# Loading the input activations already transposed from the host, with the row-major copy fetched later for the norm statistics

A Trainium2 kernel in Tile, reviewed for correctness before it was run.

## The reference

~~~python
import math
import jax, jax.numpy as jnp
from jax import lax
import numpy as np
D_MODEL = 2048
BATCH = 1
SEQ = 256
DEPTH = 1
MIX_WIDTH = D_MODEL // 2
N_BRANCHES = 3
EPS = 1e-6
CHUNK = 128
GM_WIDTH = MIX_WIDTH
GM_GROUP_CH = 128
GM_GROUPS = GM_WIDTH // GM_GROUP_CH
S5_WIDTH = MIX_WIDTH
S5_GROUP_CH = 16
S5_GROUPS = S5_WIDTH // S5_GROUP_CH
S5_STATE = 64
DT_MIN = 1e-3
DT_MAX = 1e-1
SB_WIDTH = MIX_WIDTH
SB_HEAD_DIM = 128
SB_HEADS = SB_WIDTH // SB_HEAD_DIM
SB_BLOCK = 128
PROJ_COLS = 2 * GM_WIDTH + S5_WIDTH + 3 * SB_WIDTH + N_BRANCHES * D_MODEL
D_FF = 4 * D_MODEL
kernel_name = "hybrid_gated_gmlp_s5_stickbreak"
def rmsnorm(x, g):
    xf = x.astype(jnp.float32)
    y = xf * lax.rsqrt(jnp.mean(xf * xf, axis=-1, keepdims=True) + EPS)
    return (y * g.astype(jnp.float32)).astype(x.dtype)
def gmlp_mixer(uv, norm_g, w_s, b_s):
    bsz, seq, _ = uv.shape
    z = jax.nn.gelu(uv)
    u, v = jnp.split(z, 2, axis=-1)
    v = rmsnorm(v, norm_g)
    v = v.reshape(bsz, seq // CHUNK, CHUNK, GM_GROUPS, GM_GROUP_CH)
    w = jnp.tril(w_s)
    mixed = jnp.einsum('gts,bcsgh->bctgh', w, v) + jnp.transpose(b_s)[None, None, :, :, None]
    return u * mixed.reshape(bsz, seq, GM_WIDTH)
def s5_mixer(xin, lam_re, lam_im, log_dt, b_re, b_im, c_re, c_im, d, w_glu, b_glu):
    f32 = jnp.float32
    bsz, seq, _ = xin.shape
    u = xin.astype(f32).reshape(bsz, seq, S5_GROUPS, S5_GROUP_CH)
    lam_re = lam_re.astype(f32)
    lam_im = lam_im.astype(f32)
    b_re = b_re.astype(f32)
    b_im = b_im.astype(f32)
    dt = jnp.exp(log_dt.astype(f32))[:, None]
    mag = jnp.exp(lam_re * dt)
    ab_re = mag * jnp.cos(lam_im * dt)
    ab_im = mag * jnp.sin(lam_im * dt)
    den = lam_re * lam_re + lam_im * lam_im
    n_re = ab_re - 1.0
    n_im = ab_im
    k_re = (n_re * lam_re + n_im * lam_im) / den
    k_im = (n_im * lam_re - n_re * lam_im) / den
    bb_re = k_re[..., None] * b_re - k_im[..., None] * b_im
    bb_im = k_re[..., None] * b_im + k_im[..., None] * b_re
    bu_re = jnp.einsum('blgh,gph->blgp', u, bb_re)
    bu_im = jnp.einsum('blgh,gph->blgp', u, bb_im)
    a_re = jnp.broadcast_to(ab_re, bu_re.shape)
    a_im = jnp.broadcast_to(ab_im, bu_im.shape)
    def combine(e_i, e_j):
        ar_i, ai_i, br_i, bi_i = e_i
        ar_j, ai_j, br_j, bi_j = e_j
        return (ar_j * ar_i - ai_j * ai_i,
                ar_j * ai_i + ai_j * ar_i,
                ar_j * br_i - ai_j * bi_i + br_j,
                ar_j * bi_i + ai_j * br_i + bi_j)
    _, _, s_re, s_im = lax.associative_scan(combine, (a_re, a_im, bu_re, bu_im), axis=1)
    y = (jnp.einsum('blgp,ghp->blgh', s_re, c_re.astype(f32))
         - jnp.einsum('blgp,ghp->blgh', s_im, c_im.astype(f32)))
    y = y.reshape(bsz, seq, S5_WIDTH) + d.astype(f32) * xin.astype(f32)
    g = jax.nn.gelu(y)
    out = g * jax.nn.sigmoid(g @ w_glu.astype(f32) + b_glu.astype(f32))
    return out.astype(xin.dtype)
def stick_breaking_attention(q, k, v):
    f32 = jnp.float32
    seq = q.shape[2]
    scale = SB_HEAD_DIM ** -0.5
    outs = []
    for blk in range(seq // SB_BLOCK):
        t0 = blk * SB_BLOCK
        t1 = t0 + SB_BLOCK
        qb = q[:, :, t0:t1].astype(f32)
        kb = k[:, :, :t1].astype(f32)
        vb = v[:, :, :t1].astype(f32)
        z = jnp.einsum('bhtd,bhsd->bhts', qb, kb) * scale
        mask = jnp.arange(t1)[None, :] < jnp.arange(t0, t1)[:, None]
        log_1m = jnp.where(mask, jax.nn.log_sigmoid(-z), 0.0)
        after = lax.cumsum(log_1m, axis=3, reverse=True) - log_1m
        w = jnp.where(mask, jnp.exp(jax.nn.log_sigmoid(z) + after), 0.0)
        outs.append(jnp.einsum('bhts,bhsd->bhtd', w, vb))
    return jnp.concatenate(outs, axis=2).astype(q.dtype)
def setup_inputs(seed: int = 0) -> dict:
    key = jax.random.key(seed)
    ks = jax.random.split(key, 32)
    def nrm(k, shape, scale):
        return jax.random.normal(k, shape, jnp.float32) * scale
    x = nrm(ks[0], (BATCH, SEQ, D_MODEL), 1.0)
    norm1_g = 1.0 + nrm(ks[1], (DEPTH, D_MODEL), 0.05)
    w_in = nrm(ks[2], (DEPTH, D_MODEL, PROJ_COLS), D_MODEL ** -0.5)
    b_gate = nrm(ks[3], (DEPTH, N_BRANCHES, D_MODEL), 0.1)
    gm_norm_g = 1.0 + nrm(ks[4], (DEPTH, GM_WIDTH), 0.05)
    gm_w_s = nrm(ks[5], (DEPTH, GM_GROUPS, CHUNK, CHUNK), CHUNK ** -0.5)
    gm_b_s = 1.0 + nrm(ks[6], (DEPTH, GM_GROUPS, CHUNK), 0.1)
    s5_lambda_re = -0.5 + nrm(ks[7], (DEPTH, S5_GROUPS, S5_STATE), 0.01)
    s5_lambda_im = (math.pi * jnp.arange(S5_STATE, dtype=jnp.float32))[None, None, :] \
        + nrm(ks[8], (DEPTH, S5_GROUPS, S5_STATE), 0.01)
    s5_log_dt = jax.random.uniform(ks[9], (DEPTH, S5_GROUPS), jnp.float32,
                                   math.log(DT_MIN), math.log(DT_MAX))
    s5_b_re = nrm(ks[10], (DEPTH, S5_GROUPS, S5_STATE, S5_GROUP_CH), (2 * S5_GROUP_CH) ** -0.5)
    s5_b_im = nrm(ks[11], (DEPTH, S5_GROUPS, S5_STATE, S5_GROUP_CH), (2 * S5_GROUP_CH) ** -0.5)
    s5_c_re = nrm(ks[12], (DEPTH, S5_GROUPS, S5_GROUP_CH, S5_STATE), (2 * S5_STATE) ** -0.5)
    s5_c_im = nrm(ks[13], (DEPTH, S5_GROUPS, S5_GROUP_CH, S5_STATE), (2 * S5_STATE) ** -0.5)
    s5_d = nrm(ks[14], (DEPTH, S5_WIDTH), 1.0)
    s5_w_glu = nrm(ks[15], (DEPTH, S5_WIDTH, S5_WIDTH), S5_WIDTH ** -0.5)
    s5_b_glu = nrm(ks[16], (DEPTH, S5_WIDTH), 0.02)
    w_branch = nrm(ks[17], (DEPTH, N_BRANCHES, MIX_WIDTH, D_MODEL), MIX_WIDTH ** -0.5)
    w_out = nrm(ks[18], (DEPTH, D_MODEL, D_MODEL), D_MODEL ** -0.5)
    norm2_g = 1.0 + nrm(ks[19], (DEPTH, D_MODEL), 0.05)
    w_mlp_in = nrm(ks[20], (DEPTH, D_MODEL, D_FF), D_MODEL ** -0.5)
    w_mlp_out = nrm(ks[21], (DEPTH, D_FF, D_MODEL), D_FF ** -0.5)
    final_g = 1.0 + nrm(ks[22], (D_MODEL,), 0.05)
    return {"x": x, "norm1_g": norm1_g, "w_in": w_in, "b_gate": b_gate,
            "gm_norm_g": gm_norm_g, "gm_w_s": gm_w_s, "gm_b_s": gm_b_s,
            "s5_lambda_re": s5_lambda_re, "s5_lambda_im": s5_lambda_im, "s5_log_dt": s5_log_dt,
            "s5_b_re": s5_b_re, "s5_b_im": s5_b_im, "s5_c_re": s5_c_re, "s5_c_im": s5_c_im,
            "s5_d": s5_d, "s5_w_glu": s5_w_glu, "s5_b_glu": s5_b_glu,
            "w_branch": w_branch, "w_out": w_out, "norm2_g": norm2_g,
            "w_mlp_in": w_mlp_in, "w_mlp_out": w_mlp_out, "final_g": final_g}
def reference(x, norm1_g, w_in, b_gate, gm_norm_g, gm_w_s, gm_b_s,
              s5_lambda_re, s5_lambda_im, s5_log_dt, s5_b_re, s5_b_im, s5_c_re, s5_c_im,
              s5_d, s5_w_glu, s5_b_glu, w_branch, w_out, norm2_g,
              w_mlp_in, w_mlp_out, final_g):
    bsz, seq, _ = x.shape
    o_a = 2 * GM_WIDTH
    o_b = o_a + S5_WIDTH
    o_c = o_b + 3 * SB_WIDTH
    for l in range(DEPTH):
        h = rmsnorm(x, norm1_g[l])
        proj = h @ w_in[l]
        uv = proj[..., :o_a]
        s5_in = proj[..., o_a:o_b]
        qkv = proj[..., o_b:o_c].reshape(bsz, seq, 3, SB_HEADS, SB_HEAD_DIM)
        qkv = jnp.transpose(qkv, (2, 0, 3, 1, 4))
        gates = jax.nn.sigmoid(proj[..., o_c:].reshape(bsz, seq, N_BRANCHES, D_MODEL) + b_gate[l])
        y_a = gmlp_mixer(uv, gm_norm_g[l], gm_w_s[l], gm_b_s[l])
        y_b = s5_mixer(s5_in, s5_lambda_re[l], s5_lambda_im[l], s5_log_dt[l],
                       s5_b_re[l], s5_b_im[l], s5_c_re[l], s5_c_im[l],
                       s5_d[l], s5_w_glu[l], s5_b_glu[l])
        y_c = stick_breaking_attention(qkv[0], qkv[1], qkv[2])
        y_c = jnp.transpose(y_c, (0, 2, 1, 3)).reshape(bsz, seq, SB_WIDTH)
        ys = jnp.stack([y_a, y_b, y_c], axis=2)
        br = jnp.einsum('blnw,nwd->blnd', ys, w_branch[l])
        merged = jnp.sum(gates * br, axis=2)
        x = x + merged @ w_out[l]
        h2 = rmsnorm(x, norm2_g[l])
        x = x + jnp.square(jax.nn.relu(h2 @ w_mlp_in[l])) @ w_mlp_out[l]
    return rmsnorm(x, final_g)
_drawn_inputs = setup_inputs
def setup_inputs(seed=0):
    import zlib
    import numpy as np
    out = dict(_drawn_inputs(seed))
    spreads = {}
    factors = {'gm_norm_g': 5.006,
     's5_lambda_re': 64.0,
     's5_lambda_im': 45.24,
     's5_log_dt': 45.616,
     's5_b_re': 63.56,
     's5_b_im': 63.864,
     's5_c_re': 63.32,
     's5_c_im': 63.056,
     's5_b_glu': 51.375}
    for name, (base, spread) in spreads.items():
        noise = np.random.default_rng([zlib.crc32(name.encode()), seed]).standard_normal(out[name].shape)
        drawn = base * np.exp(spread * noise) if base else spread * noise
        out[name] = __import__('jax').numpy.asarray(drawn.astype(out[name].dtype))
    for name, factor in factors.items():
        out[name] = (out[name] * factor).astype(out[name].dtype)
    return out
~~~

## The kernel before

This version passed the check below.

Parts that the change does not touch are left out, as marked.

~~~python
import math
from contextlib import ExitStack
import numpy as np
import concourse.bass as bass
import concourse.tile as tile
from concourse import mybir
from concourse._compat import with_exitstack
F32 = mybir.dt.float32
F32R = mybir.dt.float32r
I32 = mybir.dt.int32
AF = mybir.ActivationFunctionType
ALU = mybir.AluOpType
AX = mybir.AxisListType
P = 128
D = 2048
T = 256
NT = T // P
KT = D // P
MIX = 1024
MT = MIX // P
FF = 8192
NPAIR = 32
EPS = 1e-6
NACT = 32
NWARM = 6
NWARM2 = 3
NRAW = 4
MANUAL = [getattr(mybir.EngineType, n) for n in ("PE", "DVE", "Activation", "SP")]
UNIT_NS = 2560.0
NCRED = 2
MAGIC = 12582912.0
C_G1, C_G2, C_BG, C_GM, C_D, C_GLU = 0, 16, 32, 80, 88, 96
NCOLS = 104
class Split:
    def __init__(self, ctx, nkt, name):
        self.ctx, self.name = ctx, name
        self.t = [None] * (nkt // 2)
    def pair(self, i):
        if self.t[i] is None:
            self.t[i] = self.ctx.a4([P, 2, 2, T], F32R, f"{self.name}{i}")
        return self.t[i]
    def hi(self, kt):
        return self.pair(kt // 2)[:, kt % 2, 0, :]
    def lo(self, kt):
        return self.pair(kt // 2)[:, kt % 2, 1, :]
class Ctx:
    pass
class Metered:
    def __init__(self, eng):
        self.eng, self.spent = eng, 0.0
    def __getattr__(self, name):
        fn = getattr(self.eng, name)
        def call(*a, **kw):
            o = kw.get("out", a[0] if a else None)
            n = 1
            for d in o.shape[1:]:
                n *= d
            if name == "tensor_reduce":
                n = 16
            fast = name in ("tensor_scalar", "memset", "tensor_copy")
            self.spent += (180 if n <= 128 else 65) + n * (0.52 if fast else 1.042)
            return fn(*a, **kw)
        return call
@with_exitstack
def hybrid_trunk(
    ctx: ExitStack,
    tc: tile.TileContext,
    x: bass.AP,
    w_in: bass.AP,
    w_br: bass.AP,
    w_out: bass.AP,
    w_glu: bass.AP,
    w_m1: bass.AP,
    w_m2: bass.AP,
    cols: bass.AP,
    final_g: bass.AP,
    gm_ws: bass.AP,
    gm_bs: bass.AP,
    s5_par: bass.AP,
    s5_b: bass.AP,
    s5_c: bass.AP,
    out: bass.AP,
):
    nc = tc.nc
    V, S, G, PE = Metered(nc.vector), nc.scalar, nc.gpsimd, nc.tensor
    ctx.enter_context(tc.manual_schedule(engines=set(MANUAL)))
    const = ctx.enter_context(tc.tile_pool(name="const", bufs=1))
    acts = ctx.enter_context(tc.tile_pool(name="acts", bufs=NACT))
    wraw = ctx.enter_context(tc.tile_pool(name="wraw", bufs=NRAW))
    whi = ctx.enter_context(tc.tile_pool(name="whi", bufs=4))
    wlo = ctx.enter_context(tc.tile_pool(name="wlo", bufs=4))
    s5w = ctx.enter_context(tc.tile_pool(name="s5w", bufs=2))
    dram = ctx.enter_context(tc.tile_pool(name="dram", bufs=1, space=bass.MemoryType.DRAM))
    ps_mm = ctx.enter_context(tc.tile_pool(name="ps_mm", bufs=4, space=bass.MemoryType.PSUM))
    ps_sd = ctx.enter_context(tc.tile_pool(name="ps_sd", bufs=4, space=bass.MemoryType.PSUM))
    env = Ctx()
    def a4(shape, dt, name):
        return acts.tile(shape, dt, tag="a4", name=name)
    env.a4 = a4
    def cst(shape, name, dt=F32):
        return const.tile(shape, dt, tag=name, name=name)
    def t2k(shape, name):
        return s5w.tile(shape, F32, tag="t2k", name=name)
    def side(name):
        return ps_sd.tile([P, 512], F32, tag="sd", name=name)
    units = []
    def add_units(src, g, k0, k1):
        r = []
        for ku in range(k0, k1):
            r.append(len(units))
            units.append(src[g, ku])
        return r
    plan = []
    for kind, i, g in (("s5", 0, 4), ("s5", 1, 5), ("q", 0, 6), ("k", 0, 8), ("v", 0, 10),
                       ("q", 1, 7), ("k", 1, 9), ("v", 1, 11),
                       ("vg", 0, 2), ("vg", 1, 3), ("u", 0, 0), ("u", 1, 1)):
        plan.append((kind, i, add_units(w_in, g, 0, 8)))
    for d in range(4):
        for n in (2, 0):
            plan.append((f"gate{n}", d, add_units(w_in, 12 + 4 * n + d, 0, 8)))
            plan.append((f"br{n}", d, add_units(w_br[n], d, 0, 4)))
    for d in range(4):
        plan.append(("gate1", d, add_units(w_in, 12 + 4 + d, 0, 8)))
    for i in range(2):
        plan.append(("glu", i, add_units(w_glu, i, 0, 4)))
    for d in range(4):
        plan.append(("br1", d, add_units(w_br[1], d, 0, 4)))
    for i in range(4):
        plan.append(("out", i, add_units(w_out, i, 0, 8)))
    for q in range(4):
        for i in range(4):
            plan.append(("m1", (q, i), add_units(w_m1, 4 * q + i, 0, 8)))
        for i in range(4):
            plan.append(("m2", (q, i), add_units(w_m2, i, 8 * q, 8 * q + 8)))
    raws, loaded = [], {}
    def dma_to(n, parts=1):
        while len(raws) <= min(n, len(units) - 1):
            u = len(raws)
            raw = wraw.tile([P, 2, 512], F32, tag="raw", name=f"raw{u}")
            w = 2 // parts
            for k in range(0, 2, w):
                nc.sync.dma_start(raw[:, k:k + w, :], units[u][:, k:k + w, :])
            raws.append(raw)
    nconv = [0]
    def conv_to(n, parts=1):
        while nconv[0] <= min(n, len(units) - 1):
            u = nconv[0]
            dma_to(u)
            raw = raws[u]
            raws[u] = None
            if u >= len(units) - 4:
                hi, lo = (a4([P, 2, 512], F32R, f"{n_}{u}") for n_ in ("hi", "lo"))
            else:
                hi = whi.tile([P, 2, 512], F32R, tag="hi", name=f"hi{u}")
                lo = wlo.tile([P, 2, 512], F32R, tag="lo", name=f"lo{u}")
            w = 2 // parts
            for j in range(parts):
                k = slice(j * w, j * w + w)
                S.copy(hi[:, k, :], raw[:, k, :])
                V.tensor_sub(lo[:, k, :], raw[:, k, :], hi[:, k, :].bitcast(F32))
            loaded[u] = (hi, lo)
            nconv[0] += 1
    BAR = "bar"
    tasks = []
    credit = [0.0]
    def pump():
        credit[0] = min(credit[0] + UNIT_NS - V.spent, NCRED * UNIT_NS)
        V.spent = 0.0
        for ent in list(tasks):
            while credit[0] > V.spent:
                try:
                    c = next(ent[1])
                except StopIteration:
                    tasks.remove(ent)
                    break
                if c == BAR:
                    break
    def drain(name):
        for ent in list(tasks):
            if ent[0] == name:
                for _ in ent[1]:
# ... lines 182 to 187 left out
    def flush():
        due = [f for n, f in late if n <= slot[0]]
        late[:] = [e for e in late if e[0] > slot[0]]
        for f in due:
            f()
    def later(n, f):
        late.append((slot[0] + n, f))
    def begin_unit(u, lead):
        dma_to(u + 5)
        conv_to(u + lead)
        flush()
        return loaded.pop(u)
    def end_unit():
        pump()
        slot[0] += 1
    def run_T(us, src, evac, lead=3, mid=None, delay=1):
        ps = [ps_mm.tile([P, 2, T], F32, tag="mm", name=f"mm{us[0]}_{b}") for b in range(2)]
        nk = len(us)
        for i, u in enumerate(us):
            hi, lo = begin_unit(u, lead)
            for nb in range(4):
                po = ps[nb // 2][:, nb % 2, :]
                for k in range(2):
                    kt = 2 * i + k
                    wh = hi[:, k, nb * P:(nb + 1) * P]
                    PE.matmul(po, lhsT=wh, rhs=src.hi(kt), start=kt == 0 and nb % 2 == 0, stop=False)
                    PE.matmul(po, lhsT=wh, rhs=src.lo(kt), start=False, stop=False)
                if nb == 1 and mid is not None:
                    mid(i)
            for nb in range(4):
                po = ps[nb // 2][:, nb % 2, :]
                for k in range(2):
                    kt = 2 * i + k
                    PE.matmul(po, lhsT=lo[:, k, nb * P:(nb + 1) * P], rhs=src.hi(kt), start=False,
                              stop=kt == 2 * nk - 1 and nb % 2 == 1)
            if i == nk - 1:
                for b in range(2):
                    late.append((slot[0] + delay, lambda b=b: evac(b, ps[b])))
                flush()
            end_unit()
    def run_N(us, src, evac):
        ps = [ps_mm.tile([P, 512], F32, tag="mm", name=f"mm{us[0]}_{tt}") for tt in range(NT)]
        nk = len(us)
        for i, u in enumerate(us):
            hi, lo = begin_unit(u, 3)
            for part in range(2):
                for tt in range(NT):
                    for k in range(2):
                        kt = 2 * i + k
                        xh = src.hi(kt)[:, tt * P:(tt + 1) * P]
                        xl = src.lo(kt)[:, tt * P:(tt + 1) * P]
                        if part == 0:
                            PE.matmul(ps[tt], lhsT=xh, rhs=hi[:, k, :], start=kt == 0, stop=False)
                            PE.matmul(ps[tt], lhsT=xl, rhs=hi[:, k, :], start=False, stop=False)
                        else:
                            PE.matmul(ps[tt], lhsT=xh, rhs=lo[:, k, :], start=False,
                                      stop=kt == 2 * nk - 1)
            if i == nk - 1:
                for tt in range(NT):
                    late.append((slot[0] + 1, lambda tt=tt: evac(tt, ps[tt])))
            end_unit()
    def run_last(us, src, evac):
        w = []
        nk = len(us)
        for tt, c0, c1 in ((0, 0, 512), (1, 0, 256), (1, 256, 512)):
            ps = ps_mm.tile([P, 512], F32, tag="mm", name=f"mml{tt}_{c0}")
            po = ps[:, 0:c1 - c0]
            for kt in range(2 * nk):
                if kt % 2 == 0 and tt == 0:
                    w.append(begin_unit(us[kt // 2], 7))
                    slot[0] += 1
                hi, lo = (t[:, kt % 2, c0:c1] for t in w[kt // 2])
                xh = src.hi(kt)[:, tt * P:(tt + 1) * P]
                xl = src.lo(kt)[:, tt * P:(tt + 1) * P]
                PE.matmul(po, lhsT=xh, rhs=hi, start=kt == 0, stop=False)
                PE.matmul(po, lhsT=xh, rhs=lo, start=False, stop=False)
                PE.matmul(po, lhsT=xl, rhs=hi, start=False, stop=kt == 2 * nk - 1)
            evac(tt, c0, c1, po)
    def inv_rms(ss, n, name):
        w = ss.shape[1]
        s = cst([P, w], name + "_s")
        V.tensor_reduce(out=s, in_=ss, axis=AX.X, op=ALU.add)
        V.tensor_scalar(out=s, in0=s, scalar1=1.0 / n, scalar2=EPS, op0=ALU.mult, op1=ALU.add)
        r = cst([P, w], name + "_r")
        G.tensor_tensor(r, s, mhalf[:, 0:w], ALU.pow)
        return r
    def sumsq(src, acc, junk):
        S.activation(junk, src, AF.Square, accum_out=acc)
    def split1(dst, kt, src):
        S.copy(dst.hi(kt), src)
        V.tensor_sub(dst.lo(kt), src, dst.hi(kt).bitcast(F32))
    def split2(dst, i, src):
        t = dst.pair(i)
        S.copy(t[:, :, 0, :], src)
        V.tensor_sub(t[:, :, 1, :], src, t[:, :, 0, :].bitcast(F32))
    def transposes(chunk, half, name):
        pts = []
        for j in range(2):
            pt = side(f"{name}_{j}")
            for tt in range(NT):
                PE.transpose(pt[:, tt * P:(tt + 1) * P],
                             chunk[:, tt, (2 * half + j) * P:(2 * half + j + 1) * P], ident)
            pts.append(pt)
        return pts
    def split_scaled(pts, dst, kt0, gcol):
        for j, pt in enumerate(pts):
            kt = kt0 + j
            sc = colv[:, gcol + kt:gcol + kt + 1]
            S.activation(dst.hi(kt), pt[:, :T], AF.Copy, scale=sc)
            V.scalar_tensor_tensor(out=dst.lo(kt), in0=pt[:, :T], scalar=sc,
                                   in1=dst.hi(kt).bitcast(F32), op0=ALU.mult, op1=ALU.subtract)
    xt = [a4([P, NT, 512], F32, f"x{c}") for c in range(4)]
    def load_x(c, lo=0, hi=512):
        nc.sync.dma_start(xt[c][:, :, lo:hi],
                          x[:, c * 512 + lo:c * 512 + hi].rearrange("(a p) c -> p a c", p=P))
    load_x(0, 0, 256)
    dma_to(0, parts=2)
    load_x(0, 256, 512)
    dma_to(1)
    load_x(1)
    dma_to(2)
    load_x(2)
    dma_to(3)
    load_x(3)
    mhalf = cst([P, NT], "mhalf")
    V.memset(mhalf, -0.5)
    S.copy(cst([P, NT], "warm"), mhalf)
    colv = cst([P, NCOLS], "colv")
    S.dma_start(colv, cols)
    par = cst([P, 3, NPAIR], "par")
    S.dma_start(par, s5_par)
    ones = cst([P, P], "ones")
    G.memset(ones, 1.0)
    ident = cst([P, P], "ident")
    G.affine_select(out=ident, in_=ones, pattern=[[1, P]], compare_op=ALU.is_equal,
                    fill=0.0, base=0, channel_multiplier=-1)
    nones = cst([P, P], "nones")
    G.memset(nones, -1.0)
    ntri = cst([P, P], "ntri")
    G.affine_select(out=ntri, in_=nones, pattern=[[-1, P]], compare_op=ALU.is_gt,
                    fill=0.0, base=0, channel_multiplier=1)
    pw = side("pwarm")
    wz = cst([P, P], "wz")
    V.memset(wz, 0.0)
    def warm(n):
        for i in range(n):
            PE.matmul(pw[:, 0:P], lhsT=wz, rhs=wz, start=True, stop=True)
    warm(NWARM)
    xs = Split(env, KT, "xs")
    ss1 = cst([P, NT, 4], "ss1")
    ssv = cst([P, NT, 2], "ssv")
    ss2 = cst([P, NT, 4], "ss2")
    ss3 = cst([P, NT, 5], "ss3")
    V.memset(ss3, 0.0)
    rbc = cst([P, T], "rbc")
    r1 = []
    def x_half(i):
        c, half = divmod(i, 2)
        pt = transposes(xt[c], half, f"xt{i}")
        if i == 0:
            warm(NWARM2)
        split_scaled(pt, xs, 2 * i, C_G1)
    def norm1_sums():
        for c in range(4):
            for tt in range(NT):
                sumsq(xt[c][:, tt, :], ss1[:, tt, c:c + 1], xt[c][:, tt, :])
            yield BAR
        yield from norm1_rows()
    def norm1_rows():
        r1.append(inv_rms(ss1, D, "r1"))
        yield BAR
        diag = [t2k([P, P], f"diag{tt}") for tt in range(NT)]
        for tt in range(NT):
            V.tensor_scalar(out=diag[tt], in0=ident, scalar1=r1[0][:, tt:tt + 1], scalar2=None, op0=ALU.mult)
        yield BAR
        pr = side("prow")
        for tt in range(NT):
            PE.matmul(pr[:, tt * P:(tt + 1) * P], lhsT=ones, rhs=diag[tt], start=True, stop=True)
        yield BAR
        S.copy(rbc, pr[:, :T])
    s5x = [a4([P, 4, T], F32, f"s5x{i}") for i in range(2)]
    gs = Split(env, MT, "gs")
    ud = dram.tile([P, MT, 2, T], F32R, name="ud")
    bd = dram.tile([P, MT, 2, 2 * P], F32R, name="bd")
    st = {}
    def s5_split_b():
        for i in range(2):
            br = a4([P, 4, 2 * P], F32, f"br{i}")
            S.dma_start(br, s5_b[:, 4 * i:4 * i + 4])
            yield BAR
            yield BAR
            hi = a4([P, 4, 2 * P], F32R, f"bh{i}")
            lo = a4([P, 4, 2 * P], F32R, f"bl{i}")
            S.copy(hi, br)
            V.tensor_sub(lo, br, hi.bitcast(F32))
            yield 1135
            yield BAR
            G.dma_start(bd[:, 4 * i:4 * i + 4, 0, :], hi)
            G.dma_start(bd[:, 4 * i:4 * i + 4, 1, :], lo)
    def s5_split_u(i):
        hi = a4([P, 4, T], F32R, f"uh{i}")
        lo = a4([P, 4, T], F32R, f"ul{i}")
        S.copy(hi, s5x[i])
        V.tensor_sub(lo, s5x[i], hi.bitcast(F32))
        yield 1135
        yield BAR
        G.dma_start(ud[:, 4 * i:4 * i + 4, 0, :], hi)
        G.dma_start(ud[:, 4 * i:4 * i + 4, 1, :], lo)
    def dve_exp(dst, src, name):
        sh = list(src.shape)
        def tmp(n, dt=F32):
            return s5w.tile(sh, dt, tag="e" + n, name=f"{name}_{n}", bufs=1)
        xc, n, r, p, n1 = tmp("x"), tmp("n"), tmp("r"), tmp("p"), tmp("m")
        V.tensor_scalar(out=xc, in0=src, scalar1=-104.0, scalar2=89.0, op0=ALU.max, op1=ALU.min)
        V.tensor_scalar(out=n, in0=xc, scalar1=1.4426950408889634, scalar2=MAGIC, op0=ALU.mult, op1=ALU.add)
        V.tensor_scalar(out=n, in0=n, scalar1=-MAGIC, scalar2=None, op0=ALU.add)
        V.scalar_tensor_tensor(out=r, in0=n, scalar=-0.693359375, in1=xc, op0=ALU.mult, op1=ALU.add)
        V.scalar_tensor_tensor(out=r, in0=n, scalar=2.12194440e-4, in1=r, op0=ALU.mult, op1=ALU.add)
        yield 500
        V.tensor_scalar(out=p, in0=r, scalar1=1.0 / 5040, scalar2=None, op0=ALU.mult)
        for f in (720, 120, 24, 6, 2, 1):
            V.scalar_tensor_tensor(out=p, in0=p, scalar=1.0 / f, in1=r, op0=ALU.add, op1=ALU.mult)
        V.tensor_scalar(out=p, in0=p, scalar1=1.0, scalar2=None, op0=ALU.add)
        yield 800
        V.tensor_scalar(out=n1, in0=n, scalar1=0.5, scalar2=MAGIC, op0=ALU.mult, op1=ALU.add)
        V.tensor_scalar(out=n1, in0=n1, scalar1=-MAGIC, scalar2=None, op0=ALU.add)
        V.tensor_sub(n, n, n1)
        for i, m in enumerate((n1, n)):
            e = tmp(f"i{i}", I32)
            V.tensor_scalar(out=e, in0=m, scalar1=8388608.0, scalar2=127.0 * 8388608.0,
                            op0=ALU.mult, op1=ALU.add)
            V.tensor_mul(p if i == 0 else dst, p, e.bitcast(F32))
        yield 700
    def s5_prep():
        lre, lim, ldt = par[:, 0, :], par[:, 1, :], par[:, 2, :]
        sh = [P, NPAIR]
        def tl(n):
            return cst(sh, "s5_" + n)
        dt, mag, a, b = tl("dt"), tl("mag"), tl("a"), tl("b")
        yield from dve_exp(dt, ldt, "edt")
        V.tensor_mul(a, lre, dt)
        yield from dve_exp(mag, a, "emag")
        V.tensor_mul(a, lim, dt)
        V.tensor_scalar(out=b, in0=a, scalar1=0.15915494309189535, scalar2=MAGIC, op0=ALU.mult, op1=ALU.add)
        V.tensor_scalar(out=b, in0=b, scalar1=-MAGIC, scalar2=None, op0=ALU.add)
        for c in (-6.28125, -0.0019350051879882812, -3.019916050561733e-07):
            V.scalar_tensor_tensor(out=a, in0=b, scalar=c, in1=a, op0=ALU.mult, op1=ALU.add)
        V.tensor_scalar(out=a, in0=a, scalar1=-3.1415925, scalar2=3.1415925, op0=ALU.max, op1=ALU.min)
        cs = cst([P, 2, NPAIR], "s5_cs")
        sh_ = tl("shalf")
        yield 700
        yield BAR
        S.activation(cs[:, 1, :], a, AF.Sin)
        S.activation(sh_, a, AF.Sin, scale=0.5)
        yield BAR
        V.tensor_mul(sh_, sh_, sh_)
        V.tensor_scalar(out=cs[:, 0, :], in0=sh_, scalar1=-2.0, scalar2=1.0, op0=ALU.mult, op1=ALU.add)
        nre, nim, den = tl("nre"), tl("nim"), tl("den")
        V.tensor_mul(nre, mag, cs[:, 0, :])
        V.tensor_scalar(out=nre, in0=nre, scalar1=-1.0, scalar2=None, op0=ALU.add)
        V.tensor_mul(nim, mag, cs[:, 1, :])
        V.tensor_mul(den, lre, lre)
        V.tensor_mul(a, lim, lim)
        V.tensor_add(den, den, a)
        V.reciprocal(den, den)
        yield 1000
        kre, kim = tl("kre"), tl("kim")
        V.tensor_mul(kre, nre, lre)
        V.tensor_mul(a, nim, lim)
        V.tensor_add(kre, kre, a)
        V.tensor_mul(kre, kre, den)
        V.tensor_mul(kim, nim, lre)
        V.tensor_mul(a, nre, lim)
        V.tensor_sub(kim, kim, a)
        V.tensor_mul(kim, kim, den)
        yield 800
        e1 = a4([P, 2, NPAIR, 16], F32, "e1")
        e16 = a4([P, 2, NPAIR, 8], F32, "e16")
        t1 = s5w.tile([P, 2, NPAIR, 8], F32, tag="T1", name="et1", bufs=1)
        t2 = s5w.tile([P, 2, NPAIR, 8], F32, tag="T2", name="et2", bufs=1)
# ... lines 468 to 493 left out
    def s5_run():
# ... lines 495 to 498 left out
        def stack(ch):
            h, c = divmod(ch, 2)
            bs = s5w.tile([P, 2, 2 * P], F32R, tag="bs", name=f"bs{ch}")
            su = s5w.tile([P, 2, T], F32R, tag="su", name=f"su{ch}")
# ... lines 503 to 507 left out
            if c == 1:
                ct = s5w.tile([P, 2, 4, 32], F32, tag="ct", name=f"ct{h}", bufs=1)
# ... lines 510 to 520 left out
        def bu_evac(ch):
            bu = a4([P, 2, 2, T], F32, f"bu{ch}")
            for j, pb in enumerate(pbs.pop(ch)):
                S.copy(bu[:, :, j, :], pb.rearrange("p (r t) -> p r t", r=2))
            bu_of[ch] = bu
        def make_ck(h):
            ct = cts.pop(h)
            ck = s5w.tile([P, 2, 4, 32], F32, tag="ck", name=f"ck{h}")
            u1 = s5w.tile([P, 2, 4, 32], F32, tag="T1", name=f"cu1_{h}", bufs=1)
            u2 = s5w.tile([P, 2, 4, 32], F32, tag="T2", name=f"cu2_{h}", bufs=1)
# ... lines 531 to 539 left out
        def table_a(ch):
            j0 = 2 * ch
            cs = tab[ch] = a4([P, 2, 2, T], F32, f"cs{ch}")
            t1 = s5w.tile([P, 2, 2, P], F32, tag="T1", name=f"tt1_{ch}", bufs=1)
            t2 = s5w.tile([P, 2, 2, P], F32, tag="T2", name=f"tt2_{ch}", bufs=1)
# ... lines 545 to 574 left out
        def rotate(cs, z, sign):
            t1 = s5w.tile([P, 2, 2, T], F32, tag="T1", name="rt1", bufs=1)
            t2 = s5w.tile([P, 2, 2, T], F32, tag="T2", name="rt2", bufs=1)
# ... lines 578 to 660 left out
    yc = Split(env, MT, "yc")
    def attention(half):
        scale = 1.0 / math.sqrt(P)
        fl = "p e b t -> p (e b t)"
        for hb in (2 * half, 2 * half + 1):
            hs = (2 * hb, 2 * hb + 1)
            pz = []
# ... lines 668 to 673 left out
            yield BAR
            za = a4([P, 2, 3, P], F32, f"za{hb}")
            le = a4([P, 2, 3, P], F32, f"le{hb}")
            for e in range(2):
                S.activation(za[:, e].rearrange("p b t -> p (b t)"), pz[e][:, 0:T + P], AF.Copy, scale=scale)
                G.affine_select(out=za[:, e, 0:3:2, :], in_=za[:, e, 0:3:2, :], pattern=[[0, 2], [1, P]],
                                compare_op=ALU.is_gt, fill=-1e30, base=0, channel_multiplier=-1)
            yield BAR
            sp = a4([P, 2, 3, P], F32, f"sp{hb}")
            zf, lf, sf = za.rearrange(fl), le.rearrange(fl), sp.rearrange(fl)
            S.activation(lf, zf, AF.Abs)
# ... lines 685 to 723 left out
    def gmlp_load():
        ws = a4([P, MT, P], F32, "ws")
        S.dma_start(ws, gm_ws)
        bs = a4([P, MT, P], F32, "bs")
        S.dma_start(bs, gm_bs.partition_broadcast(P))
        gm.update(ws=ws, bs=bs)
# ... lines 730 to 770 left out
    def finish(tt):
        r = inv_rms(ss3[:, tt:tt + 1, :], D, f"r3_{tt}")
        for c in range(4):
# ... lines 774 to 776 left out
            else:
                S.activation(v, v, AF.Copy, scale=r)
            nc.sync.dma_start(out[tt * P:(tt + 1) * P, c * 512:(c + 1) * 512], v)
    b2t = [P, 2, T]
    rb = rbc[:, None, :].to_broadcast(b2t)
    def do_proj(kind, i, us):
        dsts = {"s5": s5x, "q": qT, "k": kT, "u": uT}[kind]
        def ev(b, ps):
            if dsts[i] is None:
                dsts[i] = a4([P, 4, T], F32, f"{kind}{i}")
            dst = dsts[i]
            o = dst[:, 2 * b:2 * b + 2, :]
# ... lines 789 to 795 left out
            if kind == "s5" and b == 1:
                spawn(f"su{i}", s5_split_u(i))
                if i == 1:
                    spawn("s5", s5_go(), front=False)
        run_T(us, xs, ev)
    def s5_go():
        while any(n in ("s5p", "s5b", "su0", "su1") for n, _ in tasks):
# ... lines 803 to 806 left out
    def do_nat(kind, i, us):
        dsts = vN if kind == "v" else vg
        def ev(tt, ps):
            if tt == 0:
                dsts[i] = a4([P, NT, 512], F32, f"{kind}{i}")
            dst = dsts[i]
            S.activation(dst[:, tt, :], ps, AF.Gelu_apprx_tanh if kind == "vg" else AF.Copy,
                         scale=r1[0][:, tt:tt + 1])
            if kind == "vg":
                sumsq(dst[:, tt, :], ssv[:, tt, i:i + 1], ps)
            if kind == "v" and tt == 1:
                spawn(f"att{i}", attention(i))
            if kind == "vg" and i == 1 and tt == 1:
                spawn("gmlp", gmlp())
        if kind == "vg" and i == 1:
            gmlp_load()
        run_N(us, xs, ev)
    def do_gate(n, d, us):
        def ev(b, ps):
            if b == 0:
                gate[n, d] = a4([P, 4, T], F32, f"gate{n}_{d}")
            gt = gate[n, d]
            V.tensor_mul(gt[:, 2 * b:2 * b + 2, :], ps, rb)
            def act():
                for nb in (2 * b, 2 * b + 1):
                    c = C_BG + 16 * n + 4 * d + nb
                    S.activation(gt[:, nb, :], gt[:, nb, :], AF.Sigmoid, bias=colv[:, c:c + 1])
            later(1 + b, act)
        run_T(us, xs, ev)
    def do_branch(n, d, us):
        if n != 1:
            drain({2: "att1", 0: "gmlp"}[n])
        def ev(b, ps):
            gt = gate[n, d]
            if n == 2:
                merged[d] = gt
            g = gt[:, 2 * b:2 * b + 2, :]
            m = merged[d][:, 2 * b:2 * b + 2, :]
            V.tensor_mul(g, g, ps)
            if n != 2:
                V.tensor_add(m, m, g)
            if n == 1:
                split2(ms, 2 * d + b, m)
        run_T(us, {2: yc, 0: ya, 1: yb}[n], ev)
    def do_glu(i, us):
        if i == 0:
            drain("s5")
        def ev(b, ps):
            t = t2k([P, 2, T], f"glu{i}_{b}")
            for e in range(2):
                c = C_GLU + 4 * i + 2 * b + e
                S.activation(t[:, e, :], ps[:, e, :], AF.Sigmoid, bias=colv[:, c:c + 1])
            V.tensor_mul(t, t, s5x[i][:, 2 * b:2 * b + 2, :])
            split2(yb, 2 * i + b, t)
        run_T(us, gs, ev, delay=0)
    def do_out(c, us):
        t = a4([P, NT, 512], F32, f"x2_{c}")
        S.dma_start(t, x[:, c * 512:(c + 1) * 512].rearrange("(a p) c -> p a c", p=P))
        x2.append(t)
        def ev(tt, ps):
            V.tensor_add(t[:, tt, :], t[:, tt, :], ps)
            sumsq(t[:, tt, :], ss2[:, tt, c:c + 1], ps)
            if tt == 1:
                spawn(f"tr{c}", tr())
                if c == 3:
                    spawn("r2", rr(), front=False)
        def tr():
            for half in range(2):
                yield BAR
                pts = transposes(t, half, f"zt{c}_{half}")
                yield BAR
                split_scaled(pts, xs2, 4 * c + 2 * half, C_G2)
                yield 800
        def rr():
            r2 = inv_rms(ss2, D, "r2")
            rsq = st2["rsq"] = cst([P, NT], "rsq")
            yield BAR
            V.tensor_mul(rsq, r2, r2)
        run_N(us, ms, ev)
    def do_m1(q, i, us):
        if i == 0:
            ffs[q] = Split(env, 16, f"ff{q}_")
        def ev(b, ps):
            t = t2k([P, 2, T], f"relu{q}_{i}_{b}")
            S.activation(t, ps, AF.Relu)
            def square():
                V.tensor_mul(t, t, t)
                split2(ffs[q], 2 * i + b, t)
            later(1, square)
        run_T(us, xs2, ev)
    def do_m2(q, c, us):
        if q == 3 and c == 0:
            for j in range(2):
                f = a4([P, 2, 512], F32, f"fg{j}")
                S.dma_start(f, final_g[j * 1024:(j + 1) * 1024].rearrange("(a c) -> a c", a=2)
                            .partition_broadcast(P))
                fg.extend((f[:, 0, :], f[:, 1, :]))
        def ev_at(tt, c0, c1, ps):
            v = x2[c][:, tt, c0:c1]
            V.scalar_tensor_tensor(out=v, in0=ps, scalar=st2["rsq"][:, tt:tt + 1], in1=v,
                                   op0=ALU.mult, op1=ALU.add)
            if q == 3:
                part = c + (c0 > 0)
                sumsq(v, ss3[:, tt, part:part + 1], ps)
                V.tensor_mul(v, v, fg[c][:, c0:c1])
                if c == 3 and c1 == 512:
                    finish(tt)
        if (q, c) == (3, 3):
            run_last(us, ffs[q], ev_at)
        else:
            run_N(us, ffs[q], lambda tt, ps: ev_at(tt, 0, 512, ps))
    for kind, arg, us in plan:
        if kind == "s5" and arg == 0:
            x_half(0)
            conv_to(0, parts=2)
            def ev0(b, ps):
                V.tensor_mul(s5x[0][:, 2 * b:2 * b + 2, :], ps, rb)
                if b == 1:
                    spawn("su0", s5_split_u(0))
            def mid0(i):
                if i == 0:
                    x_half(1)
                elif i in (1, 3, 5):
                    x_half(i + 1)
                    conv_to(i + 1)
                    x_half(i + 2)
                conv_to(max(i + 1, {4: 6, 5: 7, 6: 8, 7: 10}.get(i, 0)))
                if i == 6:
                    spawn("rows", norm1_sums())
                if i == 7:
                    spawn("s5p", s5_prep(), front=False)
                    spawn("s5b", s5_split_b(), front=False)
            run_T(us, xs, ev0, lead=0, mid=mid0, delay=8)
        elif kind in ("s5", "q", "k", "u"):
            do_proj(kind, arg, us)
        elif kind in ("v", "vg"):
            do_nat(kind, arg, us)
        elif kind.startswith("gate"):
            do_gate(int(kind[4]), arg, us)
        elif kind.startswith("br"):
            do_branch(int(kind[2]), arg, us)
        elif kind == "glu":
            do_glu(arg, us)
        elif kind == "out":
            do_out(arg, us)
        elif kind == "m1":
            do_m1(*arg, us)
        else:
            do_m2(*arg, us)
def _tiles(w):
    k, n = w.shape
    return np.ascontiguousarray(w.reshape(k // 256, 2, P, n // 512, 512).transpose(3, 0, 2, 1, 4))
def _cols(v):
    return v.reshape(-1, P).T
def _layout(x, norm1_g, w_in, b_gate, gm_norm_g, gm_w_s, gm_b_s, s5_lambda_re, s5_lambda_im, s5_log_dt,
            s5_b_re, s5_b_im, s5_c_re, s5_c_im, s5_d, s5_w_glu, s5_b_glu, w_branch, w_out, norm2_g,
            w_mlp_in, w_mlp_out, final_g):
    a = {}
    a["x"] = x.reshape(T, D)
    a["w_in"] = _tiles(w_in[0])
    a["w_br"] = np.stack([_tiles(w_branch[0, n]) for n in range(3)])
    a["w_out"] = _tiles(w_out[0])
    a["w_glu"] = _tiles(s5_w_glu[0])
    a["w_m1"] = _tiles(w_mlp_in[0])
    a["w_m2"] = _tiles(w_mlp_out[0])
    a["cols"] = np.concatenate([_cols(norm1_g[0]), _cols(norm2_g[0]), _cols(b_gate[0]), _cols(gm_norm_g[0]),
                                _cols(s5_d[0]), _cols(s5_b_glu[0])], axis=1)
    a["final_g"] = final_g
    a["gm_ws"] = gm_w_s[0].transpose(2, 0, 1)
    a["gm_bs"] = gm_b_s[0]
    def states(v):
        return v.reshape(NPAIR, P).T
    par = np.empty((P, 3, NPAIR), np.float32)
    par[:, 0] = states(s5_lambda_re[0])
    par[:, 1] = states(s5_lambda_im[0])
    par[:, 2] = states(np.broadcast_to(s5_log_dt[0][:, None], (64, 64)))
    a["s5_par"] = par
    b = np.zeros((4, 2, 16, 8, 2, 2, 64), np.float32)
    c = np.zeros((2, 64, 8, 2, 4, 2, 16), np.float32)
    for ri, (bb, cc) in enumerate(((s5_b_re, s5_c_re), (s5_b_im, s5_c_im))):
        bb = bb[0].reshape(8, 4, 2, 64, 16)
        cc = cc[0].reshape(8, 4, 2, 16, 64)
        for r in range(2):
            b[:, r, :, :, ri, r, :] = bb[:, :, r].transpose(1, 3, 0, 2)
            c[r, :, :, ri, :, r, :] = cc[:, :, r].transpose(3, 0, 1, 2)
    a["s5_b"] = b.reshape(P, 8, 2 * P)
    a["s5_c"] = c.reshape(P, 8, 2, 4, 32)
    return {n: np.ascontiguousarray(v) for n, v in a.items()}
def kernel(**inputs):
    import concourse.bacc as _bacc
    from concourse.bass_utils import run_bass_kernel_spmd as _run
    nc = _bacc.Bacc("TRN2", target_bir_lowering=False, num_devices=1)
    arrays = {f"in_{n}": v for n, v in _layout(**{n: np.asarray(v) for n, v in inputs.items()}).items()}
    args = {n[3:]: nc.dram_tensor(n, v.shape, mybir.dt.from_np(v.dtype), kind="ExternalInput").ap()
            for n, v in arrays.items()}
    args["out"] = nc.dram_tensor("out_0", (T, D), F32, kind="ExternalOutput").ap()
    with tile.TileContext(nc) as tc:
        hybrid_trunk(tc, **args)
    r = _run(nc, [arrays], core_ids=[0])
    return r.results[0]["out_0"].reshape(1, T, D)
~~~

## The change

The first projection needs x with channels on the partitions. Instead of building that with PE transposes through PSUM, the host now supplies `xT`, and four `xf` tiles are loaded straight into SBUF and scaled and split into the hi/lo pairs of `xs`. The row-major `xt` tiles are needed only for the sums of squares, so their loads move into units 2 to 5 of the first projection, off the startup path. The PE warm-up becomes a single run of twelve matmuls.

~~~diff
--- before.py
+++ after.py
@@ -21,10 +21,9 @@
 FF = 8192
 NPAIR = 32
 EPS = 1e-6
 NACT = 32
-NWARM = 6
-NWARM2 = 3
+NWARM = 12
 NRAW = 4
 MANUAL = [getattr(mybir.EngineType, n) for n in ("PE", "DVE", "Activation", "SP")]
 UNIT_NS = 2560.0
 NCRED = 2
@@ -65,8 +64,9 @@
 def hybrid_trunk(
     ctx: ExitStack,
     tc: tile.TileContext,
     x: bass.AP,
+    xT: bass.AP,
     w_in: bass.AP,
     w_br: bass.AP,
     w_out: bass.AP,
     w_glu: bass.AP,
@@ -296,20 +296,22 @@
             S.activation(dst.hi(kt), pt[:, :T], AF.Copy, scale=sc)
             V.scalar_tensor_tensor(out=dst.lo(kt), in0=pt[:, :T], scalar=sc,
                                    in1=dst.hi(kt).bitcast(F32), op0=ALU.mult, op1=ALU.subtract)
     xt = [a4([P, NT, 512], F32, f"x{c}") for c in range(4)]
-    def load_x(c, lo=0, hi=512):
-        nc.sync.dma_start(xt[c][:, :, lo:hi],
-                          x[:, c * 512 + lo:c * 512 + hi].rearrange("(a p) c -> p a c", p=P))
-    load_x(0, 0, 256)
+    xf = [a4([P, 4, T], F32, f"xf{c}") for c in range(4)]
+    def load_xT(c, lo=0, hi=4):
+        nc.sync.dma_start(xf[c][:, lo:hi, :], xT[c, :, lo:hi, :])
+    def load_x(c):
+        nc.sync.dma_start(xt[c], x[:, c * 512:(c + 1) * 512].rearrange("(a p) c -> p a c", p=P))
+    load_xT(0, 0, 2)
     dma_to(0, parts=2)
-    load_x(0, 256, 512)
+    load_xT(0, 2, 4)
     dma_to(1)
-    load_x(1)
+    load_xT(1)
     dma_to(2)
-    load_x(2)
+    load_xT(2)
     dma_to(3)
-    load_x(3)
+    load_xT(3)
     mhalf = cst([P, NT], "mhalf")
     V.memset(mhalf, -0.5)
     S.copy(cst([P, NT], "warm"), mhalf)
     colv = cst([P, NCOLS], "colv")
@@ -342,12 +344,9 @@
     rbc = cst([P, T], "rbc")
     r1 = []
     def x_half(i):
         c, half = divmod(i, 2)
-        pt = transposes(xt[c], half, f"xt{i}")
-        if i == 0:
-            warm(NWARM2)
-        split_scaled(pt, xs, 2 * i, C_G1)
+        split_scaled([xf[c][:, 2 * half + j, :] for j in range(2)], xs, 2 * i, C_G1)
     def norm1_sums():
         for c in range(4):
             for tt in range(NT):
                 sumsq(xt[c][:, tt, :], ss1[:, tt, c:c + 1], xt[c][:, tt, :])
@@ -923,8 +922,10 @@
                 V.tensor_mul(s5x[0][:, 2 * b:2 * b + 2, :], ps, rb)
                 if b == 1:
                     spawn("su0", s5_split_u(0))
             def mid0(i):
+                if i in (2, 3, 4, 5):
+                    load_x(i - 2)
                 if i == 0:
                     x_half(1)
                 elif i in (1, 3, 5):
                     x_half(i + 1)
@@ -962,8 +963,9 @@
             s5_b_re, s5_b_im, s5_c_re, s5_c_im, s5_d, s5_w_glu, s5_b_glu, w_branch, w_out, norm2_g,
             w_mlp_in, w_mlp_out, final_g):
     a = {}
     a["x"] = x.reshape(T, D)
+    a["xT"] = x.reshape(T, 4, 4, P).transpose(1, 3, 2, 0)
     a["w_in"] = _tiles(w_in[0])
     a["w_br"] = np.stack([_tiles(w_branch[0, n]) for n in range(3)])
     a["w_out"] = _tiles(w_out[0])
     a["w_glu"] = _tiles(s5_w_glu[0])
~~~

## The check

The check is the build for the chip, then a run in the instruction-level simulator with its race detector on. The run must end, and the outputs must be finite and agree with the reference within bounds. The ways it can end:

A. it passes
B. a data race: two accesses to the same memory (SBUF, PSUM or DRAM) that nothing orders, a PSUM bank conflict among them
C. a semaphore race: a wait that different increments can meet, or an increment or clear that is not ordered with a wait and can change what the wait sees
D. deadlock or hang: instructions wait on each other for ever, whether the build finds the cycle, the simulator stops, or the run times out
E. NaN or inf turns up in an output or on the way
F. wrong values: finite, but they differ from the reference by more than the check allows
G. a read of memory that was never written or still holds another tile's data, or an access out of bounds
H. the build refuses the kernel: no space, an operand or instruction that the hardware rules do not allow, or a check of the builder such as low-precision accumulation
I. the chip stops the program with an error

## The review, before the run

**Layout of the new operand.** The host builds `x.reshape(T, 4, 4, P).transpose(1, 3, 2, 0)`, so `xT[c, p, q, t]` is channel `512c + 128q + p` at time t. `x_half(i)` takes `c, half = divmod(i, 2)` and `q = 2 * half + j`, and writes `kt = 2i + j = 4c + 2*half + j`. Channel `128*kt + p` is the same channel, so the gain column `gcol + kt` and the weight rows still match. `_layout` makes the array contiguous. The name `in_xT` becomes the keyword `xT`, which the signature now has.

**Shapes and dtypes.** `xf[c][:, q, :]` is `[P, 256]`, so `pt[:, :T]` in `split_scaled` stays legal. Both sides of `load_xT` are `[P, hi-lo, 256]`. The vector op now takes two SBUF tensors and an SBUF scalar. All start at partition 0, so the Trainium skill's VectorE rule about inputs in different quadrants is not touched. F32 in and F32R out was already used in `split2`. The old transposes only moved values, so the numbers fed to the split are the same.

**Coverage and order of xf.** The SP queue carries xf0 first half, raw0, xf0 second half, raw1, xf1, raw2, xf2, raw3, xf3. Four raws fit `NRAW = 4`, so none of these loads waits for a slot. `x_half` is called for 0 before the loop, 1 at unit 0, 2 and 3 at unit 1, 4 and 5 at unit 3, 6 and 7 at unit 5. Unit i reads pair i, always written by an earlier call. Tile orders each DMA before its readers.

**The delayed xt loads (least trusted place).** `if i in (2, 3, 4, 5): load_x(i - 2)` loads all four chunks. Their only reader is `norm1_sums`, spawned at unit 6 and first pumped at that unit's end, so every read is traced after its write.

SP runs in program order, so each load sits behind a raw that needs a conversion:
- At unit 2, `dma_to(u + 5)` has queued raw7, which waits for conversion 3. `mid0(2)` emits it through `conv_to(3)`.
- At unit 5, `load_x(3)` sits behind raw10, which waits for conversion 6. `mid0(5)` emits it.

Those conversions depend on raws and xf tiles earlier on SP, and on hi/lo slots freed by earlier matmuls. None waits for xt. The first `sumsq` of xt on Activation comes after conversion 8, so no cycle closes.

**Slots of tag a4.** Each xf tile is 4 × 256 × 4 = 4 KiB, equal to the existing size. Slots are taken at the first write, so the early `tile()` calls for `xt` cost nothing. Before unit 7 the live set is at most 4 xf + 4 xt + 8 xs = 16 of 32. The last reads of xf are in `x_half(7)` at unit 5, before `s5_prep` and `s5_split_b` are spawned. From there the live set equals the old one.

**Task pacing.** `pump` depends on `V.spent`. The removed work was PE only, and the vector ops keep their output shapes, so credits and task steps are unchanged. `rbc` is traced around slot 13, before `ev0` fires at 7 + 8 = 15.

**PSUM.** Sixteen `sd` tiles disappear. `pwarm` is written by `warm(12)` with `start=True` and never read, as before. The remaining `sd` users start their own groups. By the Trainium skill's PSUM page a first matmul clears its bank's bits, so the `mm` accumulation order does not rely on the removed transposes.

**Leftovers.** `transposes` and `ident` are still used by `tr` and by `diag`. No visible code uses `NWARM2` or the old `load_x` bounds. `sumsq` in place on xt has lost its PE reader, so one hazard fewer. `do_out` reloads x into its own tiles.

**Numerics.** `inv_rms`, the row broadcast and the split are unchanged.

Chances: A 94%, B 1%, C 0.5%, D 1.5%, E 0.5%, F 1%, G 0.5%, H 0.8%, I 0.2%.

Forecast: A.

## The result

The version deadlocked.

~~~text
DeadlockException: Deadlock detected!
Tile raw8_267 (needed by I-268, InstDMACopy from kernel.py::142) is waiting for a slot of tag 'raw' of pool 'wraw' (bufs=4); all of that tag's slots are held by raw4_159, raw5_161, raw6_196, raw7_236.
If the tiles on a line above must be live at the same time, raise bufs= for their tag or give some of them another tag.
  line 1005, in kernel: with tile.TileContext(nc) as tc:
~~~

## The repair

A later version passed the same check. Against the failing version:

~~~diff
--- before.py
+++ after.py
@@ -295,19 +295,19 @@
             sc = colv[:, gcol + kt:gcol + kt + 1]
             S.activation(dst.hi(kt), pt[:, :T], AF.Copy, scale=sc)
             V.scalar_tensor_tensor(out=dst.lo(kt), in0=pt[:, :T], scalar=sc,
                                    in1=dst.hi(kt).bitcast(F32), op0=ALU.mult, op1=ALU.subtract)
     xt = [a4([P, NT, 512], F32, f"x{c}") for c in range(4)]
     xf = [a4([P, 4, T], F32, f"xf{c}") for c in range(4)]
     def load_xT(c, lo=0, hi=4):
         nc.sync.dma_start(xf[c][:, lo:hi, :], xT[c, :, lo:hi, :])
     def load_x(c):
-        nc.sync.dma_start(xt[c], x[:, c * 512:(c + 1) * 512].rearrange("(a p) c -> p a c", p=P))
+        S.dma_start(xt[c], x[:, c * 512:(c + 1) * 512].rearrange("(a p) c -> p a c", p=P))
     load_xT(0, 0, 2)
     dma_to(0, parts=2)
     load_xT(0, 2, 4)
     dma_to(1)
     load_xT(1)
     dma_to(2)
     load_xT(2)
     dma_to(3)
     load_xT(3)
@@ -917,27 +917,27 @@
     for kind, arg, us in plan:
         if kind == "s5" and arg == 0:
             x_half(0)
             conv_to(0, parts=2)
             def ev0(b, ps):
                 V.tensor_mul(s5x[0][:, 2 * b:2 * b + 2, :], ps, rb)
                 if b == 1:
                     spawn("su0", s5_split_u(0))
             def mid0(i):
-                if i in (2, 3, 4, 5):
-                    load_x(i - 2)
                 if i == 0:
                     x_half(1)
                 elif i in (1, 3, 5):
                     x_half(i + 1)
                     conv_to(i + 1)
                     x_half(i + 2)
                 conv_to(max(i + 1, {4: 6, 5: 7, 6: 8, 7: 10}.get(i, 0)))
+                if i in (2, 3, 4, 5):
+                    load_x(i - 2)
                 if i == 6:
                     spawn("rows", norm1_sums())
                 if i == 7:
                     spawn("s5p", s5_prep(), front=False)
                     spawn("s5b", s5_split_b(), front=False)
             run_T(us, xs, ev0, lead=0, mid=mid0, delay=8)
         elif kind in ("s5", "q", "k", "u"):
             do_proj(kind, arg, us)
         elif kind in ("v", "vg"):
~~~

## Which parts matter

Each of these was run through the same check:

- only the part of the repair at lines 304 to 304 (from `nc.sync.dma_start(xt[c], x[:, c * 512:(c + 1) * 512].rearrange("(a p) `) of the failing version: passed the check
- only the part of the repair at lines 926 to 927 (from `if i in (2, 3, 4, 5):`) of the failing version: read memory that it had not written, or went out of bounds ("RuntimeError: Attempt to read data for sbuf tensor x0_83 (id: 6) accessed memory that's uninitialized")
- only the part of the repair at lines 935 to 935 (from `if i == 6:`) of the failing version: deadlocked, as before

## Why

The cycle is in the fourth unit of the first projection, `i == 3`. Units 0 to 7 are that projection's own, so raw and conversion numbers equal unit numbers here. Activation, DVE, PE and SP are all in `MANUAL`, so each runs in code order.

**Code order in unit 3:**
1. `begin_unit` calls `dma_to(u + 5)`, which puts the load of raw8 on SP.
2. `mid0(3)` calls `load_x(1)`, which puts the first write of `xt[1]` on SP, behind raw8.
3. `x_half(4)` writes `xs` pair 4 for the first time, on Activation (`S.activation(dst.hi(kt), ...)`, kt 8).
4. `conv_to(4)` puts `S.copy(hi[:, k, :], raw[:, k, :])` for raw4 on Activation, behind step 3, and the DVE subtract that needs its result.

**Who waits for whom.** The waiter, raw8, stands first. Its four slots are held by raw4 to raw7, as the tool prints. The first to be freed, raw4, needs conversion 4, which stands last. That alone is harmless; the earlier version had it too.

The new link is between steps 2 and 3. `xt[1]` and `xs` pair 4 both carry tag `a4`. Tiles of one tag are first written in the order in which the code writes them. So pair 4 waits for the load of `xt[1]`, which waits on SP behind raw8. Raw8 waits for conversion 4, which waits on Activation behind pair 4.

No shortage of `a4` slots is involved. By then at most four `xf`, four `xs` pairs and `xt[0]` hold slots, 9 of 32. The data of `xt[1]` is not involved either, because `norm1_sums` is spawned only at unit 6.

**Why only unit 3.**
- In units 2 and 4 no `x_half` stands between the load and the conversion that raw7 or raw9 needs.
- In unit 5, raw10 needs conversion 6, already emitted in unit 4 by the entry `4: 6` of the lead table.

**The repair.** The line that cures it is `S.dma_start(xt[c], ...)`. The load of `xt[1]` now sits on Activation, directly before `x_half(4)` when the call stays in its old place. It no longer stands behind raw8, so the `a4` order is met. This part alone passed. It removes an edge of the cycle and is a real cure.

The other two parts move the call to after the unit's conversions. They are not needed for the verdict:
- Deleting the early call alone leaves the `xt` tiles never loaded, and the run stopped on an uninitialized read of `x0_83`.
- Adding the late call alone keeps the early SP load, so the cycle stays, and it deadlocked as before.

Moving the call while leaving the load on SP would put conversion 4 before `xt[1]` in code order and should also open the cycle; not run. A separate tag for `xt`, or a fifth raw slot so that raw8 needs only conversion 3, should also work; both not run, and SBUF space for them is not checked.

**Not settled.** The tool names only the `wraw` side. The `a4` link comes from tracing the code and Tile's rule on first writes, and it agrees with all the runs. Nothing shown says what the placement of the repaired call does for speed.

## On a chip

The build stopped at `with tile.TileContext(nc) as tc:`, so no program reached a chip. By the code, the closing edge is the order in which Tile hands out `a4` slots, not a need for data: the write of `xs` pair 4 uses nothing from `xt[1]`, and slots were free. The harm is therefore a refused build, and nothing shown suggests that a chip itself would hang on these data dependencies.

## The review in hindsight

The gap opens at "Slots are taken at the first write, so the early `tile()` calls for `xt` cost nothing." That is true as written, but it used half of the rule. Moving the first write of `xt` also moved it to a new place in the order of `a4` first writes, between the `xs` pairs, and that was not checked. The count "16 of 32" then closed a question about order with a capacity argument.

The review had picked the right place and the right queue: "each load sits behind a raw that needs a conversion". It worked out units 2 and 5 and left out unit 3, the only unit with an `x_half` between the load and the conversion that its raw needs. "None waits for xt" is the false statement: it looked only at data and at hi/lo slots.

For unit 5 it also wrote that "`mid0(5)` emits" conversion 6. The lead table has `4: 6`, so unit 4 emits it, which is why unit 5 is safe.

Writing out unit 3 as raw8, `xt[1]`, pair 4, conversion 4, with queue and tag beside each, would have shown the cycle before any run.

## What to carry to other kernels

When a load moves to a later point in the code, list the first writes of its tag in the new order and the queue of each. In Tile a tile of a shared tag can hold back the next one even with slots free, so a count of live tiles does not rule out a deadlock. On a queue kept in program order, a load behind a DMA that waits for a slot must not come, in tag order, before a write that the release of that slot depends on. Trace every trip that differs in shape, not only the first and last.
